# A change to a kernel

A Trainium2 kernel in raw Bass. Each change is traced through the code before it is run; then its result is given, and at the end why.

## The inputs

From the reference program:

~~~python
D_MODEL = 1024
BATCH = 1
SEQ = 512
DEPTH = 2
HEAD_DIM = 64
BLOCK = 128
A_HEADS = 8
A_KV = 2
WINDOW = 128
B_HEADS = 8
B_KV = 2
GRID_W = 64
C_WIDTH = 512
C_GROUPS = 4
C_GROUP_DIM = C_WIDTH // C_GROUPS
CHUNK = 128
N_BRANCH = 3
BRANCH_WIDTH = 512
ROPE_THETA = 10000.0
MEM_LEN = 256
X_HEADS = 4
X_HEAD_DIM = 128
X_WIDTH = X_HEADS * X_HEAD_DIM
D_FF = 2816
CONV_W = 3
ALPHA = (2 * DEPTH) ** 0.25
BETA = (8 * DEPTH) ** -0.25
LN_EPS = 1e-5
RMS_EPS = 1e-6
A_Q_W = A_HEADS * HEAD_DIM
A_KV_W = A_KV * HEAD_DIM
B_Q_W = B_HEADS * HEAD_DIM
B_KV_W = B_KV * HEAD_DIM
IN_SIZES = (A_Q_W, A_KV_W, A_KV_W, B_Q_W, B_KV_W, B_KV_W, 2 * C_WIDTH, N_BRANCH * D_MODEL)
D_IN = sum(IN_SIZES)
EPS = 1e-6
D_FF_2 = 4 * D_MODEL
N_EVEN = (DEPTH + 1) // 2
N_ODD = DEPTH // 2
BLOCK_Q = 128
REL_BUCKETS = 32
REL_MAX_DIST = 128
N_BIAS_HEADS = 8
SSD_D_INNER = D_MODEL
SSD_HEAD_DIM = 64
SSD_HEADS = SSD_D_INNER // SSD_HEAD_DIM
SSD_GROUPS = 4
SSD_STATE = 128
SSD_CONV = 4
RET_HEADS = 4
def setup_inputs(seed=0):
    out = dict(first_inputs(seed))
    for name, value in second_inputs(seed + 1).items():
        if name != "x":
            out[name + "_2"] = value
    return out
def setup_inputs(seed=0):
    import zlib
    import numpy as np
    out = dict(_drawn_inputs(seed))
    spreads = {}
    factors = {'b_gate': 4.392,
     'a_sink': 24.671,
     'b_q_gain': 8.0,
     'b_k_gain': 8.0,
     'c_ln_g': 8.0,
     'c_ln_b': 8.0,
     'c_bs': 8.0,
     'f_conv_b': 4.881,
     'e_conv_b_2': 5.837,
     'e_D_2': 16.477,
     'o_sinks_2': 8.0}
    for name, (base, spread) in spreads.items():
        noise = np.random.default_rng([zlib.crc32(name.encode()), seed]).standard_normal(out[name].shape)
        drawn = base * np.exp(spread * noise) if base else spread * noise
        out[name] = jnp.asarray(drawn.astype(out[name].dtype))
    for name, factor in factors.items():
        out[name] = (out[name] * factor).astype(out[name].dtype)
    return out
~~~

## The kernel

This version passes the check below. Parts that the changes do not touch are left out, as marked.

~~~python
from contextlib import ExitStack
import math
import numpy as np
import concourse.bass as bass
from concourse import mybir
ALU = mybir.AluOpType
ACT = mybir.ActivationFunctionType
AX = mybir.AxisListType.X
F32 = mybir.dt.float32
F32R = mybir.dt.float32r
ds = bass.ds
P = 128
S = 512
D = 1024
KD = D // P
NB = S // P
DEPTH = 2
# ... lines 18 to 24 left out
NEG = -1.0e30
# ... lines 26 to 31 left out
CONSTS = ["ident", "ones", "mean", "pair", "rotA", "rotB", "rotC", "dup0", "dup1", "tri", "flip",
          "row0", "row1", "row2", "row3"]
def constants():
# ... lines 35 to 49 left out
    mats = np.stack([c[n] for n in CONSTS], 1).astype(np.float32)
# ... lines 51 to 58 left out
    ropes = []
# ... lines 60 to 62 left out
    ropes = np.stack(ropes, 1)
    band = np.zeros((P, 3 * P), np.float32)
    j = np.arange(3 * P)
    band[np.abs(i[:, None] - (j[None] - P)) > P] = NEG
    diag = np.where(i[None] >= i[:, None], 0.0, NEG).astype(np.float32)
# ... lines 68 to 80 left out
class Seen:
    def __init__(self, sems):
        self.count = {}
        self.step = {}
        for sem_name, step in sems:
            self.count[sem_name] = 0
            self.step[sem_name] = step
    def __call__(self, sem_name, times=1):
        self.count[sem_name] += self.step[sem_name] * times
        return self.count[sem_name]
def build(nc, a, out, bias_dram):
    ctx = ExitStack()
    with ctx:
# ... lines 94 to 98 left out
        X = sb("x_t", [P, KD, S])
        XH = sb("x_high", [P, KD, S], F32R)
        XL = sb("x_low", [P, KD, S], F32R)
        T = sb("tiles", [P, TT, S])
        R = sb("split_tiles", [P, RT, S], F32R)
        MAT = sb("mats", [P, len(CONSTS), P])
        M = {n: MAT[:, i, :] for i, n in enumerate(CONSTS)}
        mask = sb("mask", [P, 3 * P])
        diag = sb("diag", [P, P])
        zero = sb("zero", [P, 1])
        prm = sb("params", [P, 400])
        st = sb("stats", [P, 64])
        T2 = sb("work", [P, 8, S])
        scale_rows = sb("scales", [P, P])
        MD = sb("modulations", [P, 96])
        c_wide = sb("c_columns", [P, KD, 32])
        G = ctx.enter_context(nc.psum_tensor("gemm", [P, 2, S], F32))
        Q = ctx.enter_context(nc.psum_tensor("scores", [P, 4, S], F32))
# ... lines 117 to 123 stand in the diff
            sem[f"w_landed{i}"] = s_
        class Engine:
            def __init__(self, kind, eng, waits):
                self.kind, self.eng = kind, eng
                self.ticks = {n: 0 for n in names}
                self.landed = [0] * WRING
# ... lines 130 to 136 stand in the diff
                self.seen = Seen([(n, 16 if "landed" in n or n == "out_stored" else 1) for n in waits])
            def tick(self, name, by=1):
                self.ticks[name] += by
                return self.ticks[name]
        def pick(src, idx):
            return src[:, idx:idx + 1, :]
        def fetch(me, w, n, cols):
# ... lines 144 to 146 left out
            if me.sp:
                if me.raw_free[s] is not None:
                    me.sp.wait_ge(sem[me.raw_free[s][0]], me.raw_free[s][1])
                me.sp.dma_start(W32[:, s, 0:n].rearrange("p (k n) -> p k n", n=cols), w).then_inc(w_landed[s], 16)
            return s, me.landed[s]
        def unit(me, w, K, src, bank, cols=P, N=S, ready=None, begin=True, end=True):
            n = K * cols
            s, landed = fetch(me, w, n, cols)
# ... lines 155 to 159 left out
            if me.pool:
# ... lines 161 to 165 left out
                me.pool.tensor_tensor(WL[:, h, 0:n], W32[:, s, 0:n], WH[:, h, 0:n].bitcast(F32),
                                      ALU.subtract).then_inc(sem["w_split"], 1)
# ... lines 168 to 177 left out
                        me.pe.wait_ge(sem["dve_step"], ready[k])
# ... lines 179 to 183 left out
        def unit_pair(me, weights, K, src, ready):
            slots, made = [], []
            for w in weights:
# ... lines 187 to 194 left out
                if me.pool:
# ... lines 196 to 200 left out
                    me.pool.tensor_tensor(WL[:, h, 0:K * P], W32[:, s, 0:K * P], WH[:, h, 0:K * P].bitcast(F32),
                                          ALU.subtract).then_inc(sem["w_split"], 1)
# ... lines 203 to 209 left out
                    me.pe.wait_ge(sem["dve_step"], ready[k])
# ... lines 211 to 227 left out
        def gemm(me, w, K, count, src, evac, N=S):
# ... lines 229 to 234 left out
        def wcols(w, lead, k0, K, c0, cols=P):
# ... lines 236 to 241 left out
        def split_tiles(me, z, hi, lo):
            if me.kind == "dve":
                me.eng.sem_inc(sem["dve_to_act"], 1)
                me.eng.wait_ge(sem["act_to_dve"], me.seen("act_to_dve"))
                me.eng.tensor_tensor(lo, z, hi.bitcast(F32), ALU.subtract).then_inc(sem["dve_done"], 1)
                me.eng.wait_ge(sem["dve_done"], me.seen("dve_done"))
            if me.kind == "act":
                me.eng.wait_ge(sem["dve_to_act"], me.seen("dve_to_act"))
                me.eng.activation(hi, z, ACT.Copy).then_inc(sem["act_done"], 1)
                me.eng.wait_ge(sem["act_done"], me.seen("act_done"))
                me.eng.sem_inc(sem["act_to_dve"], 1)
        def mm(me, o, l, r, start=True, stop=True):
            return me.eng.matmul(o, l, r, start=start, stop=stop)
        def dve(me, name, *args, **kw):
            if me.kind == "dve":
                fn = {"tt": me.eng.tensor_tensor, "ts": me.eng.tensor_scalar, "stt": me.eng.scalar_tensor_tensor,
                      "cp": me.eng.tensor_copy, "rec": me.eng.reciprocal, "max": me.eng.reduce_max}[name]
                fn(*args, **kw).then_inc(sem["dve_done"], 1)
                me.dve.wait_ge(sem["dve_done"], me.seen("dve_done"))
# ... lines 261 to 268 left out
                me.dve.sem_inc(sem["dve_to_pe"], 1)
                me.dve.wait_ge(sem["pe_to_dve"], me.seen("pe_to_dve"))
            if me.pe:
                me.pe.wait_ge(sem["dve_to_pe"], me.seen("dve_to_pe"))
                calls().then_inc(sem["pe_to_dve"], 1)
        def rstd(me, src, dst, scale, eps):
            if me.dve:
                me.dve.tensor_scalar(dst, src, scale, eps, ALU.mult, ALU.add).then_inc(sem["dve_done"], 1)
                me.dve.wait_ge(sem["dve_done"], me.seen("dve_done"))
                me.dve.sem_inc(sem["dve_to_act"], 1)
                me.dve.wait_ge(sem["act_to_dve"], me.seen("act_to_dve"))
            if me.act:
                me.act.wait_ge(sem["dve_to_act"], me.seen("dve_to_act"))
                me.act.activation(dst, dst, ACT.Sqrt).then_inc(sem["act_done"], 1)
                me.act.wait_ge(sem["act_done"], me.seen("act_done"))
                me.act.sem_inc(sem["act_to_dve"], 1)
            if me.dve:
                me.dve.reciprocal(dst, dst).then_inc(sem["dve_done"], 1)
                me.dve.wait_ge(sem["dve_done"], me.seen("dve_done"))
        def norm(me, z, dst, g, b=None, sq=None, center=True, eps=1e-5, n=KD, ratio=1.0, parts=None):
# ... lines 289 to 292 left out
                    me.dve.tensor_scalar(T[:, 23, :], O[:, 0, :], ratio, None, ALU.mult).then_inc(sem["dve_done"], 1)
                    me.dve.wait_ge(sem["dve_done"], me.seen("dve_done"))
# ... lines 295 to 298 left out
                                             ALU.subtract).then_inc(sem["dve_done"], 1)
                        me.eng.wait_ge(sem["dve_done"], me.seen("dve_done"))
                    me.eng.sem_inc(sem["dve_to_act"], 1)
            if me.kind == "act":
                for k in range(n):
                    me.eng.wait_ge(sem["dve_to_act"], me.seen("dve_to_act"))
# ... lines 305 to 309 left out
                last.then_inc(sem["pe_to_dve"], 1)
            if me.kind == "dve":
                me.eng.wait_ge(sem["pe_to_dve"], me.seen("pe_to_dve"))
# ... lines 313 to 315 left out
                    me.eng.tensor_tensor(dst[:, k, :], z[:, k, :], T[:, 23, :], ALU.mult).then_inc(sem["dve_done"], 1)
                    me.eng.wait_ge(sem["dve_done"], me.seen("dve_done"))
                    if g is not None:
                        me.eng.sem_inc(sem["dve_to_act"], 1)
            if me.kind == "act" and g is not None:
                for k in range(n):
                    me.eng.wait_ge(sem["dve_to_act"], me.seen("dve_to_act"))
                    bias = 0.0 if b is None else b[:, k:k + 1]
                    me.eng.activation(dst[:, k, :], dst[:, k, :], ACT.Identity, bias=bias,
                                      scale=g[:, k:k + 1]).then_inc(sem["act_done"], 1)
                    me.eng.wait_ge(sem["act_done"], me.seen("act_done"))
                    if parts is not None:
                        me.eng.activation(parts[0][:, k, :], dst[:, k, :], ACT.Copy).then_inc(sem["act_done"], 1)
                        me.eng.wait_ge(sem["act_done"], me.seen("act_done"))
                    me.eng.sem_inc(sem["act_to_dve"], 1)
            if me.kind == "dve" and g is not None:
                for k in range(n):
                    me.eng.wait_ge(sem["act_to_dve"], me.seen("act_to_dve"))
                    if parts is not None:
                        me.eng.tensor_tensor(parts[1][:, k, :], dst[:, k, :], parts[0][:, k, :].bitcast(F32),
                                             ALU.subtract).then_inc(sem["dve_done"], 1)
                        me.eng.wait_ge(sem["dve_done"], me.seen("dve_done"))
# ... lines 338 to 340 left out
                    me.dve.sem_inc(sem["dve_to_pe"], 1)
                    me.dve.wait_ge(sem["pe_to_dve"], me.seen("pe_to_dve"))
                if me.pe:
                    me.pe.wait_ge(sem["dve_to_pe"], me.seen("dve_to_pe"))
                    mm(me, Q[:, 0, :], M[rot], t[:, k, :]).then_inc(sem["pe_to_dve"], 1)
                if me.dve:
                    me.dve.tensor_tensor(tmp, Q[:, 0, :], sin, ALU.mult).then_inc(sem["dve_done"], 1)
                    me.dve.wait_ge(sem["dve_done"], me.seen("dve_done"))
                    me.dve.tensor_tensor(t[:, k, :], t[:, k, :], cos, ALU.mult).then_inc(sem["dve_done"], 1)
                    me.dve.wait_ge(sem["dve_done"], me.seen("dve_done"))
                    me.dve.tensor_tensor(t[:, k, :], t[:, k, :], tmp, ALU.add).then_inc(sem["dve_done"], 1)
                    me.dve.wait_ge(sem["dve_done"], me.seen("dve_done"))
        def to_natural(me, src, dst, nb=NB):
# ... lines 354 to 358 left out
                me.dve.sem_inc(sem["dve_to_pe"], 1)
                me.dve.wait_ge(sem["pe_to_dve"], me.seen("pe_to_dve"))
            if me.pe:
                me.pe.wait_ge(sem["dve_to_pe"], me.seen("dve_to_pe"))
                calls().then_inc(sem["pe_to_dve"], 1)
            if me.dve:
                me.dve.tensor_copy(dst,
                                   Q[:, 0, 0:nb * P].rearrange('p (c f) -> p c f', c=nb)).then_inc(sem["dve_done"], 1)
                me.dve.wait_ge(sem["dve_done"], me.seen("dve_done"))
        def softmax(me, maps, nk, scale, bias, pm, sink=None, nmap=4):
# ... lines 369 to 374 left out
                                                ALU.add).then_inc(sem["dve_done"], 1)
                    me.dve.wait_ge(sem["dve_done"], me.seen("dve_done"))
            if me.kind == "dve":
                me.eng.reduce_max(mx, logits[:, 0:nmap, :], AX).then_inc(sem["dve_done"], 1)
                me.eng.wait_ge(sem["dve_done"], me.seen("dve_done"))
                if sink is not None:
                    me.eng.tensor_tensor(mx, mx, sink, ALU.max).then_inc(sem["dve_done"], 1)
                    me.eng.wait_ge(sem["dve_done"], me.seen("dve_done"))
                    me.eng.tensor_tensor(sk, sink, mx, ALU.subtract).then_inc(sem["dve_done"], 1)
                    me.eng.wait_ge(sem["dve_done"], me.seen("dve_done"))
                me.eng.tensor_scalar(mx, mx, -inner, None, ALU.mult).then_inc(sem["dve_done"], 1)
                me.eng.wait_ge(sem["dve_done"], me.seen("dve_done"))
# ... lines 387 to 391 left out
            if me.dve:
                me.dve.sem_inc(sem["dve_to_act"], 1)
                me.dve.wait_ge(sem["act_to_dve"], me.seen("act_to_dve"))
            if me.act:
                me.act.wait_ge(sem["dve_to_act"], me.seen("dve_to_act"))
                for args, kw in calls:
                    me.act.activation(*args, **kw).then_inc(sem["act_done"], 1)
                    me.act.wait_ge(sem["act_done"], me.seen("act_done"))
                me.act.sem_inc(sem["act_to_dve"], 1)
            if me.kind == "dve":
                if sink is not None:
                    me.eng.tensor_tensor(sm, sm, sk, ALU.add).then_inc(sem["dve_done"], 1)
                    me.eng.wait_ge(sem["dve_done"], me.seen("dve_done"))
                me.eng.reciprocal(sm, sm).then_inc(sem["dve_done"], 1)
# ... lines 406 to 424 left out
        def gqa(me, qt, kdup, vn, first, nk_of, bias_of, sink, dst_h, dst_l, blk, g, fill=None):
# ... lines 426 to 461 left out
            split_tiles(me, o, hi, lo)
        def load(me, *pairs):
            if me.kind == "dve":
                me.eng.sem_inc(sem["dve_to_sp"], 1)
                me.eng.wait_ge(sem["in_landed"], me.seen("in_landed", len(pairs)))
            if me.kind == "sp":
                me.eng.wait_ge(sem["dve_to_sp"], me.seen("dve_to_sp"))
                for dst, src in pairs:
                    with nc.allow_non_contiguous_dma(reason="small parameter columns"):
                        me.eng.dma_start(dst, src).then_inc(sem["in_landed"], 16)
# ... lines 472 to 476 left out
        def dup_keys(me, src, dst):
            def calls():
                for g in range(2):
                    last = mm(me, Q[:, g, :], M[f"dup{g}"], src)
# ... lines 481 to 485 left out
                me.pe.wait_ge(sem["dve_to_pe"], me.seen("dve_to_pe"))
                calls().then_inc(sem["pe_to_dve"], 1)
            if me.dve:
                me.dve.tensor_copy(dst, Q[:, 0:2, :]).then_inc(sem["dve_done"], 1)
                me.dve.wait_ge(sem["dve_done"], me.seen("dve_done"))
# ... lines 491 to 499 stand in the diff
        c_act = prm[:, 320:328]
        def mod_unit(me, l, i, free):
            which, piece, k = i // 24, i % 24 // KD, i % KD
            half = (i // KD) % 2
            s_, landed = fetch(me, a["mod_w_2"][l, which][k * P:(k + 1) * P, piece * D:(piece + 1) * D]
# ... lines 505 to 507 left out
            if me.pe:
# ... lines 509 to 511 left out
                for j in range(4):
                    last = mm(me, O[32 * j:32 * j + 32, half, 0:256], c_wide[:, k, :],
# ... lines 514 to 516 left out
        def mod_out(me, l, i, read):
            half, n = (i // KD) % 2, 48 * l + 8 * (i // KD)
            kept, turned, made = me.tick("dve_step"), me.tick("pe_step"), me.tick("dve_step")
# ... lines 520 to 522 left out
            if me.pe:
                me.pe.wait_ge(sem["dve_step"], kept)
                for h in range(2):
                    last = me.pe.transpose(Q[:, 0, h * P:(h + 1) * P], T[:, 2, h * P:(h + 1) * P], M["ident"])
                last.then_inc(sem["pe_step"], 1)
            if me.dve:
                me.dve.wait_ge(sem["pe_step"], turned)
# ... lines 530 to 534 left out
            return R[:, k % 12, :], R[:, 12 + k % 12, :]
        def conv_ffn(me, l):
            c = PRM[l]
            start = me.tick("dve_step")
            if me.dve:
                me.dve.wait_ge(sem["dve_step"], start - 1)
# ... lines 541 to 553 stand in the diff
                if i < 48:
                    read = mod_unit(me, l, i, mods["made"].get(i // KD - 2, start))
                    mods["read"] = read if i % KD == KD - 1 else None
                    mods["i"] += 1
            def convolved(q, half, done):
                b, acc = half, T2[:, 2 * (q % 2) + half, :]
                tile, o = q + half * (D_FF // P), G[:, half, :]
                kc = [c["conv_k"][:, tile + 44 * j:tile + 44 * j + 1] for j in range(3)]
                first = me.tick("act_step")
                if me.act:
# ... lines 564 to 566 left out
                    me.act.activation(acc, o, ACT.Identity, bias=c["f_conv_b"][:, tile:tile + 1],
                                      scale=kc[1]).then_inc(sem["act_step"], 1)
                left, right = me.tick("dve_step"), me.tick("dve_step")
                if me.dve:
                    me.dve.wait_ge(sem["act_step"], first)
                    me.dve.scalar_tensor_tensor(acc[:, 1:S], o[:, 0:S - 1], kc[0], acc[:, 1:S], ALU.mult,
                                                ALU.add).then_inc(sem["dve_step"], 1)
                    me.dve.wait_ge(sem["dve_step"], left)
                    me.dve.scalar_tensor_tensor(acc[:, 0:S - 1], o[:, 1:S], kc[2], acc[:, 0:S - 1], ALU.mult,
# ... lines 576 to 578 left out
            def gated(q, ready):
# ... lines 580 to 591 left out
                if me.act:
# ... lines 593 to 595 left out
                    me.act.activation(hi, h, ACT.Copy).then_inc(sem["act_step"], 1)
                low[q] = me.tick("dve_step")
                if me.dve:
                    me.dve.wait_ge(sem["act_step"], high[q])
                    me.dve.tensor_tensor(lo, h, hi.bitcast(F32), ALU.subtract).then_inc(sem["dve_step"], 1)
# ... lines 601 to 638 left out
        def mean_part(me, j, added):
# ... lines 640 to 643 left out
            if me.pe:
                me.pe.wait_ge(sem["dve_step"], added)
                if j == KD - 1:
                    mm(me, O[:, 0, :], M["mean"], X[:, j, :], False, True).then_inc(sem["pe_step"], 1)
        def centred_norm(me, g, b, fills):
# ... lines 649 to 652 left out
            for j in range(KD):
                moved.append(me.tick("dve_step"))
                if me.dve:
                    me.dve.tensor_tensor(X[:, j, :], X[:, j, :], O[:, 0, :], ALU.subtract).then_inc(sem["dve_step"], 1)
            fills[0]()
            for j in range(KD):
                squared = me.tick("act_step")
                if me.act:
                    me.act.wait_ge(sem["dve_step"], moved[j])
                    me.act.activation(sq[j], X[:, j, :], ACT.Square).then_inc(sem["act_step"], 1)
# ... lines 663 to 727 left out
        def memory_turn(me, k):
            hi, lo = mem_tile(k)
            bank = k % 4
            flipped, high = me.tick("pe_step"), me.tick("act_step")
# ... lines 732 to 739 left out
            if me.act:
                me.act.wait_ge(sem["pe_step"], flipped)
                me.act.activation(hi, Q[:, bank, 0:MEM], ACT.Copy).then_inc(sem["act_step"], 1)
            me.memory_low[k] = me.tick("dve_step")
            if me.dve:
                me.dve.wait_ge(sem["act_step"], high)
                me.dve.tensor_tensor(lo, Q[:, bank, 0:MEM], hi.bitcast(F32), ALU.subtract).then_inc(sem["dve_step"], 1)
        def cross(me, l):
# ... lines 748 to 752 left out
            def keys(first, last):
                for j in range(first, last):
# ... lines 755 to 757 left out
                    if me.act:
                        me.act.wait_ge(sem["unit_done"], done)
                        me.act.activation((Kx if j < 4 else Vr)[:, j % 4 // 2, j % 2 * MEM:j % 2 * MEM + MEM],
                                          G[:, j % 2, 0:MEM], ACT.Copy).then_inc(sem["act_step"], 1)
# ... lines 762 to 765 left out
            for j in range(4):
                done = first_two[j] if j < 2 else unit(me, wcols(a["x_wq"], l, 0, KD, j * P), KD, xs, j % 2)
                kept_q[j] = me.tick("act_step")
                if me.act:
                    me.act.wait_ge(sem["unit_done"], done)
                    me.act.activation(Qx[:, j, :], G[:, j % 2, :], ACT.Copy).then_inc(sem["act_step"], 1)
                me.bank_freed[j % 2] = ("act_step", kept_q[j])
                if j == 2:
                    for h in range(4):
                        flipped = me.tick("pe_step")
# ... lines 776 to 783 left out
                        if me.act:
                            me.act.wait_ge(sem["pe_step"], flipped)
                            me.act.activation(Vn[:, h, :, :], Q[:, h, 0:MEM].rearrange("p (b f) -> p b f", b=2),
                                              ACT.Copy).then_inc(sem["act_step"], 1)
            scored, made_exp, scaled, turned, kept, split = {}, {}, {}, {}, {}, {}
            def scores(i):
                pr, blk = i // 4, i % 4
                scored[i] = me.tick("pe_step")
                if me.pe:
                    me.pe.wait_ge(sem["act_step"], max(kept_q[3], v_made[3], kept.get(i - 4, 0)))
# ... lines 794 to 825 left out
            def turn_over(i):
# ... lines 827 to 834 left out
                if me.act:
                    me.act.wait_ge(sem["pe_step"], turned[i])
                    me.act.activation(T2[:, 4 + i % 4, :], Q[:, i % 4, :], ACT.Copy).then_inc(sem["act_step"], 1)
            def values(i):
                pr, blk = i // 4, i % 4
                o = O[:, i % 2, 0:2 * P].rearrange("p (m q) -> p m q", m=2)
                valued, high = me.tick("pe_step"), me.tick("act_step")
                hi = R[:, 4 + 2 * pr:6 + 2 * pr, blk * P:(blk + 1) * P]
                lo = R[:, 16 + 2 * pr:18 + 2 * pr, blk * P:(blk + 1) * P]
                if me.pe:
                    me.pe.wait_ge(sem["act_step"], kept[i])
# ... lines 846 to 852 left out
                if me.act:
                    me.act.wait_ge(sem["pe_step"], valued)
                    me.act.activation(hi, o, ACT.Copy).then_inc(sem["act_step"], 1)
                split[i] = me.tick("dve_step")
                if me.dve:
                    me.dve.wait_ge(sem["act_step"], high)
                    me.dve.tensor_tensor(lo, o, hi.bitcast(F32), ALU.subtract).then_inc(sem["dve_step"], 1)
# ... lines 860 to 869 left out
            for j in range(KD):
# ... lines 871 to 873 left out
                if me.dve:
                    me.dve.wait_ge(sem["unit_done"], done)
                    me.dve.wait_ge(sem["act_step"], me.x_done)
                    me.dve.scalar_tensor_tensor(X[:, j, :], X[:, j, :], ALPHA, G[:, j % 2, :], ALU.mult,
                                                ALU.add).then_inc(sem["dve_step"], 1)
# ... lines 879 to 910 stand in the diff
            Aq, Ak, Av = T[:, 0:4, :], T[:, 4:6, :], T[:, 6, :].rearrange("p (c f) -> p c f", c=NB)
            Bq, Bk, Bv = T[:, 9:13, :], T[:, 13:15, :], T[:, 15, :].rearrange("p (c f) -> p c f", c=NB)
            cosA, sinA, cosB, sinB = T[:, 7, :], T[:, 8, :], T[:, 20, :], T[:, 21, :]
            V, U = T[:, 16:20, :], T[:, 9:13, :]
            mg = T[:, 16:24, :]
            vn = T2[:, 4:8, :].rearrange("p g (c f) -> p g c f", c=NB)
            wsT, wsr, cbs = T[:, 13, :], T[:, 14, :], T[:, 15, :]
# ... lines 918 to 924 stand in the diff
                me.pe.wait_ge(sem["dve_step"], fresh)
            if me.act:
                me.act.wait_ge(sem["dve_step"], fresh)
            def gelu_unit(n, dst, bank, done=None):
                done = done or unit(me, zi(n), KD, xs, bank)
# ... lines 930 to 935 left out
            def rope_in(bank, done, dst, cos, sin, tmp, gain, after):
                turned, kept = me.tick("dve_step"), me.tick("dve_step")
                if me.dve:
                    me.dve.wait_ge(sem["unit_done"], done)
                    if after is not None:
                        me.dve.wait_ge(sem["pe_step"], after)
                    if gain is None:
# ... lines 943 to 949 left out
                me.bank_freed[bank] = ("dve_step", kept)
                return turned, kept
            def rope_turn(rot, parts, dst, tmp, free, copied=None):
                turned, kept = parts
                ready = me.tick("pe_step")
                if me.pe:
                    me.pe.wait_ge(sem["dve_step"], max(turned, free))
                    if copied is not None:
                        me.pe.wait_ge(sem["act_step"], copied)
                    mm(me, O[:, 1, :], M[rot], tmp).then_inc(sem["pe_step"], 1)
                made = me.tick("dve_step")
                if me.dve:
                    me.dve.wait_ge(sem["dve_step"], kept)
# ... lines 963 to 989 left out
            for j in range(4):
                moved = me.tick("dve_step")
                if me.dve:
                    me.dve.tensor_tensor(V[:, j, :], V[:, j, :], T[:, 22, :],
                                         ALU.subtract).then_inc(sem["dve_step"], 1)
# ... lines 995 to 1001 left out
            if me.pe:
                me.pe.wait_ge(sem["tables"], me.tables_in[l])
# ... lines 1004 to 1006 left out
            if me.act:
                me.act.wait_ge(sem["pe_step"], w_turned)
                me.act.activation(wsT, Q[:, 0, :], ACT.Copy).then_inc(sem["act_step"], 1)
# ... lines 1010 to 1033 left out
            for j in range(4):
# ... lines 1035 to 1038 left out
                if me.act:
                    me.act.wait_ge(sem["dve_step"], scaled)
                    me.act.activation(V[:, j, :], V[:, j, :], ACT.Identity, bias=c["c_ln_b"][:, j:j + 1],
                                      scale=c["c_ln_g"][:, j:j + 1]).then_inc(sem["act_step"], 1)
# ... lines 1043 to 1046 left out
            if me.act:
                me.act.wait_ge(sem["unit_done"], done)
                me.act.activation(T2[:, 3, :], G[:, 1, :], ACT.Copy).then_inc(sem["act_step"], 1)
# ... lines 1050 to 1063 left out
            if me.act:
                me.act.wait_ge(sem["pe_step"], dup_a)
                me.act.activation(Ak, Q[:, 2:4, :], ACT.Copy).then_inc(sem["act_step"], 1)
                me.act.wait_ge(sem["pe_step"], av_t)
                me.act.activation(T[:, 6, :], Q[:, 1, :], ACT.Copy).then_inc(sem["act_step"], 1)
            g_u.append(gelu_unit(13, U[:, 1, :], 1))
            vn_made = []
            for g in range(4):
                turned = me.tick("pe_step")
# ... lines 1073 to 1092 left out
            for g in range(4):
# ... lines 1094 to 1103 left out
                high, low = me.tick("act_step"), me.tick("dve_step")
# ... lines 1105 to 1112 left out
            scored, turned, kept, valued, split, biased_at, made_exp, diag_made = {}, {}, {}, {}, {}, {}, {}, {}
# ... lines 1114 to 1138 left out
            def peak(s):
                blk, pr, g, kb, nkb = place(s)
                nk, at = nkb * P, 8 * (s % 2)
# ... lines 1142 to 1174 left out
            def inverse(s):
                at = 8 * (s % 2)
# ... lines 1177 to 1208 left out
            def values(s):
# ... lines 1210 to 1222 left out
                high = me.tick("act_step")
# ... lines 1224 to 1355 left out
            def after_unit(s):
# ... lines 1357 to 1389 left out
                elif s == 7:
                    flipped, v_made = me.tick("pe_step"), me.tick("act_step")
# ... lines 1392 to 1426 left out
            for d in range(KD):
                done = branch_unit(1, d, d % 2)
                branch_in(1, d, done, d % 2)
                high, low = me.tick("act_step"), me.tick("dve_step")
                if me.act:
                    me.act.wait_ge(sem["unit_done"], pending[37])
                    me.act.wait_ge(sem["dve_step"], merged[d])
                    me.act.activation(XH[:, d, :], mg[:, d, :], ACT.Copy).then_inc(sem["act_step"], 1)
                if me.dve:
                    me.dve.wait_ge(sem["act_step"], high)
                    me.dve.tensor_tensor(XL[:, d, :], mg[:, d, :], XH[:, d, :].bitcast(F32),
                                         ALU.subtract).then_inc(sem["dve_step"], 1)
# ... lines 1439 to 1464 left out
        def colsp(ap):
            return ap.rearrange("(t p) -> p t", p=P)
# ... lines 1467 to 1485 left out
        def sandwich_out(me):
            norm(me, Y, Y, gc[:, 8:16], sq=T[:, 0:8, :], center=False, eps=1e-6)
            if me.dve:
                me.dve.tensor_tensor(X[:], X[:], Y, ALU.add).then_inc(sem["dve_done"], 1)
# ... lines 1490 to 1499 left out
        def mlp(me, layer):
# ... lines 1501 to 1510 left out
            def relu2(q, b, done):
                r, h, (hi, lo) = T2[:, q % 4, :], T2[:, 4 + q % 2, :], ring(q)
                relu, high = me.tick("act_step"), me.tick("act_step")
# ... lines 1514 to 1523 left out
                if me.dve:
# ... lines 1525 to 1527 left out
                    me.dve.wait_ge(sem["act_step"], high)
                    me.dve.tensor_tensor(lo, h, hi.bitcast(F32), ALU.subtract).then_inc(sem["dve_step"], 1)
# ... lines 1530 to 1534 left out
            def down(first, last):
                if me.pe:
                    me.pe.wait_ge(sem["dve_step"], low[last - 1])
                for j in range(KD):
# ... lines 1539 to 1543 left out
                    if me.dve:
                        me.dve.wait_ge(sem["unit_done"], done)
                        if before is None:
# ... lines 1547 to 1563 left out
                me.dve.wait_ge(sem["dve_step"], added[KD - 1])
        def causal_blocks():
            return [(cs, cl) for cs in range(NB) for cl in range(cs, NB)]
        def ssd(me):
            w = a["e_w_in_2"][0]
# ... lines 1569 to 1575 stand in the diff
                 (gn, colsp(a["e_ssd_norm_2"][0])))
            def conv(j, o):
                t = T[:, j:j + 1, :]
                kc = [cw[:, j + 16 * q:j + 16 * q + 1] for q in range(4)]
                o3 = o.unsqueeze(1)
                if me.dve:
# ... lines 1582 to 1584 left out
                for d in (1, 2, 3):
                    if me.dve:
                        me.dve.scalar_tensor_tensor(t[:, :, d:S], o3[:, :, 0:S - d], kc[3 - d], t[:, :, d:S], ALU.mult,
# ... lines 1588 to 1590 left out
            if me.dve:
                me.dve.sem_inc(sem["dve_to_act"], 1)
                me.dve.wait_ge(sem["act_to_dve"], me.seen("act_to_dve"))
            if me.act:
                me.act.wait_ge(sem["dve_to_act"], me.seen("dve_to_act"))
                me.act.activation(T[:, 0:16, :], T[:, 0:16, :], ACT.Silu).then_inc(sem["act_done"], 1)
                me.act.wait_ge(sem["act_done"], me.seen("act_done"))
                me.act.sem_inc(sem["act_to_dve"], 1)
            dtT, dAT, acsT = T2[0:16, 0, :], T2[0:16, 1, :], T2[0:16, 3, :]
            for j in range(2):
                done = unit(me, w[j * 512:(j + 1) * 512, 3 * D:3 * D + 16].rearrange("(k p) n -> p k n", p=P), 4,
                            lambda k: xs(4 * j + k), j, cols=16)
# ... lines 1603 to 1610 left out
            if me.dve:
# ... lines 1612 to 1615 left out
                me.dve.sem_inc(sem["dve_to_act"], 1)
                me.dve.wait_ge(sem["act_to_dve"], me.seen("act_to_dve"))
            if me.act:
                me.act.wait_ge(sem["dve_to_act"], me.seen("dve_to_act"))
                me.act.activation(T2[0:16, 1, :], T2[0:16, 1, :], ACT.Exp).then_inc(sem["act_done"], 1)
                me.act.wait_ge(sem["act_done"], me.seen("act_done"))
                me.act.activation(alog[0:16, :], alog[0:16, :], ACT.Exp).then_inc(sem["act_done"], 1)
                me.act.wait_ge(sem["act_done"], me.seen("act_done"))
                me.act.sem_inc(sem["act_to_dve"], 1)
            if me.dve:
                me.dve.tensor_scalar(T2[0:16, 1, :], T2[0:16, 1, :], 1.0, None, ALU.add).then_inc(sem["dve_done"], 1)
                me.dve.wait_ge(sem["dve_done"], me.seen("dve_done"))
                me.dve.sem_inc(sem["dve_to_act"], 1)
                me.dve.wait_ge(sem["act_to_dve"], me.seen("act_to_dve"))
            if me.act:
                me.act.wait_ge(sem["dve_to_act"], me.seen("dve_to_act"))
                me.act.activation(T2[0:16, 1, :], T2[0:16, 1, :], ACT.Ln).then_inc(sem["act_done"], 1)
                me.act.wait_ge(sem["act_done"], me.seen("act_done"))
                me.act.sem_inc(sem["act_to_dve"], 1)
# ... lines 1635 to 1693 left out
            for g in range(4):
# ... lines 1695 to 1709 left out
                for cs in range(NB):
                    if me.dve:
                        me.dve.tensor_copy(CBm[:, cs, cs * P:S], Q[:, cs, cs * P:S]).then_inc(sem["dve_done"], 1)
# ... lines 1713 to 1720 left out
                for t in range(2):
# ... lines 1722 to 1773 left out
                    xt = T[:, ds(g * 2 + t, 1), :]
# ... lines 1775 to 1795 left out
        def bias_rows(me):
            sp = me.kind == "sp"
# ... lines 1798 to 1818 left out
        def toeplitz(me, tiles, v, heads, off, n):
# ... lines 1820 to 1823 left out
            def turned():
# ... lines 1825 to 1836 left out
        def diff(me):
            w = a["e_w_in_2"][0]
            sp = me.kind == "sp"
# ... lines 1840 to 1943 left out
        def retention(me):
            w = a["o_w_in_2"][0]
            sp = me.kind == "sp"
# ... lines 1947 to 1960 left out
            def pair(hp, last_pair):
                for i in range(2):
# ... lines 1963 to 2006 left out
                    if me.dve:
                        me.dve.sem_inc(sem["dve_to_act"], 1)
                        me.dve.wait_ge(sem["act_to_dve"], me.seen("act_to_dve"))
                    if me.act:
                        me.act.wait_ge(sem["dve_to_act"], me.seen("dve_to_act"))
                        me.act.activation(T[:, B + 4:B + 6, :], T[:, B + 4:B + 6, :],
                                          ACT.Silu).then_inc(sem["act_done"], 1)
                        me.act.wait_ge(sem["act_done"], me.seen("act_done"))
                        me.act.sem_inc(sem["act_to_dve"], 1)
# ... lines 2016 to 2033 left out
        def sliding(me):
            w = a["o_w_in_2"][0]
            sp = me.kind == "sp"
# ... lines 2037 to 2054 left out
        def from_second(me):
            cur[0] = me
            if me.dve:
                me.dve.wait_ge(sem["dve_step"], me.x_ready[-1])
# ... lines 2059 to 2074 left out
        def program(me):
            sp = me.kind == "sp"
            if me.kind == "dve":
                me.eng.memset(zero[:], 0.0).then_inc(sem["dve_done"], 1)
                me.eng.wait_ge(sem["dve_done"], me.seen("dve_done"))
# ... lines 2080 to 2115 stand in the diff
            from_second(me)
            for b in range(NB):
                def ot():
                    for k in range(KD):
                        last = me.eng.transpose(Q[:, k // 4, (k % 4) * P:(k % 4 + 1) * P],
                                                X[:, k, b * P:(b + 1) * P], M["ident"])
# ... lines 2122 to 2131 left out
            if me.kind == "dve":
                me.eng.sem_inc(sem["dve_to_sp"], 1)
            if sp:
                me.eng.wait_ge(sem["dve_to_sp"], me.seen("dve_to_sp"))
                me.eng.dma_start(out[0].rearrange("(b p) n -> p b n", p=P),
                                 T[:, 0:8, :].rearrange("p (b k) n -> p b (k n)", b=NB)).then_inc(sem["out_stored"], 16)
# ... lines 2138 to 2140 left out
        def _(eng):
            program(Engine("sp", eng, ["dve_to_sp", "out_stored"]))
# ... lines 2143 to 2176 left out
~~~

## The check

Each version is built for the chip and then run in the instruction-level simulator with its race detector on. The run must end, and the outputs must be finite and agree with the reference within bounds. A version can fail by a data race, a semaphore race, a deadlock, NaN or inf, wrong values, a read of memory that it has not written, or a refusal by the build. The simulator fills memory that was never written with NaN and refuses most reads of bytes that still belong to an earlier tile. The race detector takes semaphore waits and drains, with what follows from them, as order. Queue order serves between TensorE's matmuls and transposes, except in the row-tile case below; on another engine it does not order a compute instruction's write after an earlier compute instruction's read, whatever the distance. It also counts as data races, when nothing orders them, two engines on one PSUM bank and 32-partition quadrant, reads included; two matmuls from different row tiles of one tiling mode into one bank and quadrant; and two Pool instructions in which different Q7 cores both read or both write the same 16 partitions, the cores being counted from each operand's start partition. A wait on an engine's compute instruction covers its earlier compute instructions. Most reads of SBUF or PSUM bytes last written under another tensor's name are refused, padding included.

## Change 1, to the kernel above

~~~diff
--- before.py
+++ after.py
@@ -117,7 +117,7 @@
         O = ctx.enter_context(nc.psum_tensor("outs", [P, 2, S], F32))
         names = ["w_read", "w_split", "unit_done", "bank_free", "pe_to_dve", "dve_to_pe", "dve_to_act", "act_to_dve",
                  "act_to_pe", "dve_done", "act_done", "pool_done", "in_landed", "dve_to_sp", "out_stored",
-                 "dve_to_pool", "dve_step", "act_step", "pe_step", "params", "tables"]
+                 "dve_to_pool", "dve_step", "act_step", "pe_step", "params", "tables", "x_landed0", "x_landed1", "mats_landed", "c_landed"]
         sem = {n: ctx.enter_context(nc.semaphore(n)) for n in names}
         w_landed = [ctx.enter_context(nc.semaphore(f"w_landed{i}")) for i in range(WRING)]
         for i, s_ in enumerate(w_landed):
@@ -130,7 +130,7 @@
                 self.raw_free = [None] * WRING
                 self.loads, self.units = 0, 0
                 self.bank_freed = [None, None]
-                self.params_in, self.tables_in = {}, {}
+                self.params_in, self.tables_in, self.rows_in = {}, {}, {}
                 self.x_ready, self.x_done = None, 0
                 self.sp, self.pool, self.act, self.dve, self.pe = (eng if kind == k else None for k in
                                                                    ("sp", "pool", "act", "dve", "pe"))
@@ -491,9 +491,10 @@
         PRM = []
         for l in range(DEPTH):
             whole, at, PRM_l = sb(f"layer_params{l}", [P, 266]), 0, {}
+            PRM_l["all"] = whole
             for n, w_ in (("b_gate", 24), ("c_ln_g", 4), ("c_ln_b", 4), ("ln1_g", 8), ("ln1_b", 8), ("ln2_g", 8),
-                          ("ln2_b", 8), ("ln3_g", 8), ("ln3_b", 8), ("f_conv_b", 44), ("gains", 2), ("sink", 8),
-                          ("conv_k", 132)):
+                          ("ln2_b", 8), ("ln3_g", 8), ("ln3_b", 8), ("f_conv_b", 44), ("conv_k", 132), ("gains", 2),
+                          ("sink", 8)):
                 PRM_l[n] = whole[:, at:at + w_]
                 at += w_
             PRM.append(PRM_l)
@@ -541,13 +542,15 @@
                 me.dve.sem_inc(sem["dve_step"], 1)
             if me.act:
                 me.act.wait_ge(sem["dve_step"], start)
-            if l + 1 < DEPTH:
-                layer_params(me, l + 1, start)
             mul = {}
             high, low, gone = {}, {}, {}
             mods = {"i": 0, "made": {}, "read": None}
             def extra():
                 i = mods["i"]
+                if l + 1 < DEPTH and 4 <= i < 13:
+                    layer_rows(me, l + 1, me.sp, i - 4, start)
+                if l + 1 < DEPTH and i == 20:
+                    layer_columns(me, l + 1)
                 if mods["read"] is not None:
                     mods["made"][i // KD - 1] = mod_out(me, l, i - 1, mods["read"])
                     mods["read"] = None
@@ -879,32 +882,49 @@
                 me.bank_freed[j % 2] = ("dve_step", added)
                 mean_part(me, j, added)
             centred_norm(me, c["ln2_g"], c["ln2_b"], (lambda: None, lambda: None, lambda: None))
-        def layer_params(me, l, after):
-            c, sp = PRM[l], me.kind == "sp"
-            cols = ("b_gate", "c_ln_g", "c_ln_b", "ln1_g", "ln1_b", "ln2_g", "ln2_b", "ln3_g", "ln3_b", "f_conv_b")
-            me.params_in[l] = me.tick("params", 16 * (len(cols) + 8))
-            me.tables_in[l] = me.tick("tables", 16 * 4)
-            if me.sp:
-                with nc.allow_non_contiguous_dma(reason="small parameter columns"):
-                    if after is not None:
-                        me.sp.wait_ge(sem["dve_step"], after)
-                    me.sp.dma_start(T[:, 14, :].rearrange("p (g j) -> p g j", g=4),
-                                    a["c_ws"][l].rearrange("g i j -> i g j")).then_inc(sem["tables"], 16)
-                    me.sp.dma_start(T[:, 15, :], a["c_bs"][l:l + 1].rearrange("a g i -> a (g i)")
-                                    .broadcast_to([P, S])).then_inc(sem["tables"], 16)
-                    me.sp.dma_start(T[:, 7:9, :], a["ropes"][:, 0:2, :]).then_inc(sem["tables"], 16)
-                    me.sp.dma_start(T[:, 20:22, :], a["ropes"][:, 2:4, :]).then_inc(sem["tables"], 16)
-                    for n in cols:
-                        me.sp.dma_start(c[n], a[n][l].rearrange("(t p) -> p t", p=P)).then_inc(sem["params"], 16)
-                    for q, n in enumerate(("b_q_gain", "b_k_gain")):
-                        for h in range(2):
-                            me.sp.dma_start(c["gains"][64 * h:64 * h + 64, q:q + 1],
-                                            a[n][l:l + 1].rearrange("a p -> p a")).then_inc(sem["params"], 16)
-                    me.sp.dma_start(c["sink"], a["a_sink"][l:l + 1].broadcast_to([P, 8])).then_inc(sem["params"], 16)
-                    for j in range(3):
-                        me.sp.dma_start(c["conv_k"][:, 44 * j:44 * j + 44],
-                                        a["f_conv_k"][l, j].rearrange("(t p) -> p t", p=P)
-                                        ).then_inc(sem["params"], 16)
+        COLS = (("b_gate", 0, 24), ("c_ln_g", 24, 4), ("c_ln_b", 28, 4), ("ln1_g", 32, 8), ("ln1_b", 40, 8),
+                ("ln2_g", 48, 8), ("ln2_b", 56, 8), ("ln3_g", 64, 8), ("ln3_b", 72, 8), ("f_conv_b", 80, 44))
+        staged = T[:, 3, 0:3 * P].rearrange("p (t n) -> p t n", t=3)
+        def layer_rows(me, l, eng, part, after):
+            if part == 0:
+                me.tables_in[l], me.rows_in[l] = me.tick("tables", 16 * 4), me.tick("params", 16 * 17)
+            if eng is None:
+                return
+            if part == 0:
+                if after is not None:
+                    eng.wait_ge(sem["dve_step"], after)
+                eng.dma_start(T[:, 14, :].rearrange("p (g j) -> p g j", g=4),
+                              a["c_ws"][l].rearrange("g i j -> i g j")).then_inc(sem["tables"], 16)
+                eng.dma_start(T[:, 15, :], a["c_bs"][l:l + 1].rearrange("a g i -> a (g i)")
+                              .broadcast_to([P, S])).then_inc(sem["tables"], 16)
+            if part == 1:
+                eng.dma_start(T[:, 7:9, :], a["ropes"][:, 0:2, :]).then_inc(sem["tables"], 16)
+                eng.dma_start(T[:, 20:22, :], a["ropes"][:, 2:4, :]).then_inc(sem["tables"], 16)
+            if 2 <= part < 7:
+                for n, at, count in COLS[2 * part - 4:2 * part - 2]:
+                    eng.dma_start(staged[at:at + count, 0, :],
+                                  a[n][l].rearrange("(t p) -> t p", p=P)).then_inc(sem["params"], 16)
+            if part == 7:
+                taps = a["f_conv_k"][l].rearrange("j (t p) -> (j t) p", p=P)
+                eng.dma_start(staged[:, 1, :], taps[0:P]).then_inc(sem["params"], 16)
+                eng.dma_start(staged[0:4, 2, :], taps[P:P + 4]).then_inc(sem["params"], 16)
+                eng.dma_start(PRM[l]["sink"], a["a_sink"][l:l + 1].broadcast_to([P, 8])).then_inc(sem["params"], 16)
+            if part == 8:
+                for q, n in enumerate(("b_q_gain", "b_k_gain")):
+                    for h in range(2):
+                        eng.dma_start(staged[4 + q:5 + q, 2, 64 * h:64 * h + 64],
+                                      a[n][l:l + 1]).then_inc(sem["params"], 16)
+        def layer_columns(me, l):
+            turned, me.params_in[l] = me.tick("pe_step"), me.tick("dve_step")
+            if me.pe:
+                me.pe.wait_ge(sem["params"], me.rows_in[l])
+                for t, n in ((0, 124), (1, P), (2, 6)):
+                    last = me.pe.transpose(Q[:, 1, (0, 124, 252)[t]:(0, 124, 252)[t] + n], staged[0:n, t, :],
+                                           M["ident"][0:n, 0:n])
+                last.then_inc(sem["pe_step"], 1)
+            if me.dve:
+                me.dve.wait_ge(sem["pe_step"], turned)
+                me.dve.tensor_copy(PRM[l]["all"][:, 0:258], Q[:, 1, 0:258]).then_inc(sem["dve_step"], 1)
         def mixer(me, l):
             c = PRM[l]
             zi = lambda n: wcols(a["w_in"], l, 0, KD, n * P)
@@ -918,7 +938,8 @@
             nsink, rq = st[:, 48:56], st[:, 16:48].rearrange("p (b h) -> p b h", b=NB)
             fresh = me.tick("dve_step")
             if me.dve:
-                me.dve.wait_ge(sem["params"], me.params_in[l])
+                me.dve.wait_ge(sem["params"], me.rows_in[l])
+                me.dve.wait_ge(sem["dve_step"], me.params_in[l])
                 me.dve.wait_ge(sem["tables"], me.tables_in[l])
                 me.dve.tensor_scalar(nsink, c["sink"], -1.0, None, ALU.mult).then_inc(sem["dve_step"], 1)
             if me.pe:
@@ -1569,7 +1590,7 @@
             sp = me.kind == "sp"
             cw, cb_, dtb, alog, dsk, gn = (pc[:, 0:64], pc[:, 64:80], pc[:, 80:81], pc[:, 81:82], pc[:, 82:90],
                                            pc[:, 90:98])
-            load(me, *[(cw[:, 16 * j:16 * j + 16], colsp(a["e_conv_w_2"][0, j])) for j in range(4)],
+            load(me, (diag[:], a["diag"]), *[(cw[:, 16 * j:16 * j + 16], colsp(a["e_conv_w_2"][0, j])) for j in range(4)],
                  (cb_, colsp(a["e_conv_b_2"][0])), (dtb[0:16, :], a["e_dt_bias_2"][0:1].rearrange("a h -> h a")),
                  (alog[0:16, :], a["e_A_log_2"][0:1].rearrange("a h -> h a")),
                  *[(dsk[64 * h:64 * h + 64, :], a["e_D_2"][0:1, h::2].broadcast_to([64, 8])) for h in range(2)],
@@ -2080,36 +2101,59 @@
                 me.eng.sem_inc(sem["dve_to_pool"], 1)
             if me.kind == "pool":
                 me.eng.wait_ge(sem["dve_to_pool"], me.seen("dve_to_pool"))
-            load(me, (MAT[:], a["mats"] if sp else None), (mask[:], a["band"] if sp else None),
-                 (diag[:], a["diag"] if sp else None), (c_act, a["c_2"][0].rearrange("(t p) -> p t", p=P)),
-                 (T2[:].rearrange("p (b k) n -> p b (k n)", b=NB),
-                  a["x"][0].rearrange("(b p) n -> p b n", p=P) if sp else None))
-            layer_params(me, 0, None)
-            if me.dve:
-                me.dve.sem_inc(sem["dve_to_act"], 1)
-                me.dve.wait_ge(sem["act_to_dve"], me.seen("act_to_dve"))
+            if me.sp:
+                for h in range(2):
+                    me.sp.dma_start(T2[:, 4 * h:4 * h + 4, :],
+                                    a["x"][0][:, 512 * h:512 * h + 512].rearrange("(b p) n -> p b n", p=P)
+                                    ).then_inc(sem[f"x_landed{h}"], 16)
             if me.act:
-                me.act.wait_ge(sem["dve_to_act"], me.seen("dve_to_act"))
-                me.act.activation(c_act, c_act, ACT.Silu).then_inc(sem["act_done"], 1)
-                me.act.wait_ge(sem["act_done"], me.seen("act_done"))
-                me.act.sem_inc(sem["act_to_dve"], 1)
-            dve(me, "cp", c_wide[:], c_act.unsqueeze(2).broadcast_to([P, KD, 32]))
+                me.act.dma_start(MAT[:], a["mats"]).then_inc(sem["mats_landed"], 16)
+                with nc.allow_non_contiguous_dma(reason="one column of eight"):
+                    me.act.dma_start(c_act, a["c_2"][0].rearrange("(t p) -> p t", p=P)).then_inc(sem["c_landed"], 16)
+                me.act.dma_start(mask[:], a["band"]).then_inc(sem["c_landed"], 16)
+            for part in range(9):
+                layer_rows(me, 0, me.act, part, None)
+            me.x_ready, copied, marked = [], [], {}
+            def low_part(k):
+                me.x_ready.append(me.tick("dve_step"))
+                if me.dve:
+                    me.dve.wait_ge(sem["act_step"], marked[k])
+                    me.dve.tensor_tensor(XL[:, k, :], X[:, k, :], XH[:, k, :].bitcast(F32),
+                                         ALU.subtract).then_inc(sem["dve_step"], 1)
             for k in range(KD):
-                def xt():
+                flipped, kept, high = me.tick("pe_step"), me.tick("dve_step"), me.tick("act_step")
+                bank = 2 + k % 2
+                if me.pe:
+                    if k % 4 == 0:
+                        me.pe.wait_ge(sem[f"x_landed{k // 4}"], 16)
+                    if k == 0:
+                        me.pe.wait_ge(sem["mats_landed"], 16)
+                    if k >= 2:
+                        me.pe.wait_ge(sem["dve_step"], copied[k - 2])
                     for b in range(NB):
-                        last = me.eng.transpose(Q[:, 0, b * P:(b + 1) * P],
-                                                T2[:, 2 * b + k // 4, (k % 4) * P:(k % 4 + 1) * P], M["ident"])
-                    return last
-                if me.dve:
-                    me.dve.sem_inc(sem["dve_to_pe"], 1)
-                    me.dve.wait_ge(sem["pe_to_dve"], me.seen("pe_to_dve"))
-                if me.pe:
-                    me.pe.wait_ge(sem["dve_to_pe"], me.seen("dve_to_pe"))
-                    xt().then_inc(sem["pe_to_dve"], 1)
-                if me.dve:
-                    me.dve.tensor_copy(X[:, k, :], Q[:, 0, :]).then_inc(sem["dve_done"], 1)
-                    me.dve.wait_ge(sem["dve_done"], me.seen("dve_done"))
-            split_tiles(me, X[:], XH[:], XL[:])
+                        last = me.pe.transpose(Q[:, bank, b * P:(b + 1) * P],
+                                               T2[:, 4 * (k // 4) + b, (k % 4) * P:(k % 4 + 1) * P], M["ident"])
+                    last.then_inc(sem["pe_step"], 1)
+                if me.dve:
+                    me.dve.wait_ge(sem["pe_step"], flipped)
+                    me.dve.tensor_copy(X[:, k, :], Q[:, bank, :]).then_inc(sem["dve_step"], 1)
+                if me.act:
+                    me.act.wait_ge(sem["dve_step"], kept)
+                    me.act.activation(XH[:, k, :], X[:, k, :], ACT.Copy).then_inc(sem["act_step"], 1)
+                copied.append(kept)
+                if k >= 1:
+                    low_part(k - 1)
+                marked[k] = high
+            low_part(KD - 1)
+            layer_columns(me, 0)
+            silu, wide = me.tick("act_step"), me.tick("dve_step")
+            if me.act:
+                me.act.wait_ge(sem["c_landed"], 32)
+                me.act.activation(c_act, c_act, ACT.Silu).then_inc(sem["act_step"], 1)
+            if me.dve:
+                me.dve.wait_ge(sem["c_landed"], 32)
+                me.dve.wait_ge(sem["act_step"], silu)
+                me.dve.tensor_copy(c_wide[:], c_act.unsqueeze(2).broadcast_to([P, KD, 32])).then_inc(sem["dve_step"], 1)
             if True:
                 for l in range(DEPTH):
                     first_layer(me, l)
~~~

### Trace

1. Hunks in order.
 - `names` gains `x_landed0`, `x_landed1`, `mats_landed`, `c_landed`.
 - `rows_in` is added beside `params_in`.
 - `PRM_l["all"]` is added, and `conv_k` moves ahead of `gains` and `sink`.
 - `conv_ffn` drops `layer_params`. `extra` now calls `layer_rows` at i = 4..12 and `layer_columns` at i = 20.
 - `layer_params` becomes `layer_rows` (DMAs into T slots 14, 15, 7:9, 20:22, staging in T slot 3) and `layer_columns` (PE into Q bank 1, DVE out).
 - `mixer` waits on `rows_in`, then on `params_in` as a `dve_step` value.
 - `ssd` loads `diag`.
 - The start of `program` is rewritten: x by SP, the rest by ACT, transposes through Q banks 2 and 3, a per-tile split, and `c_act`/`c_wide` at the end.

2. Column offsets. Widths 24+4+4+8·6+44 give 124, so `conv_k` is 124:256, `gains` 256:258, `sink` 258:266. COLS has `f_conv_b` at 80 with 44 rows, ending at 124. The transposes have n = 124, 128, 6 and outputs 0:124, 124:252, 252:258. Taps are `"j (t p) -> (j t) p"`: 3·44 = 132 rows, with row 44j+t matching column 44j+t. Rows 0..127 go to `staged[:,1]` and 128..131 to `staged[0:4,2]`. Gains sit on rows 4 and 5, each filled in two halves of 64, so they land at columns 256 and 257. The copy 0:258 leaves `sink` to its own DMA. Every value has its place.

3. Are all read staging bytes written? Parts 2..6 take COLS[0:2] through COLS[8:10], all ten, filling rows 0..123 of slot t=0. Slot 1 has 128 rows. Slot 2 has rows 0..5. The PE reads exactly `staged[0:n, t, :]`. No unwritten row is read.

4. Increment counts. `params`: ten columns, two tap pieces, one sink, four gains = 17, so 272 per layer; the code ticks `16 * 17`. `tables`: two in part 0 and two in part 1 = 4, matching `16 * 4`. The waits are on the full totals, 272 and 544 for `params`, which the Trainium skill's DMA page requires, since intermediate values do not say which bytes landed.

5. Can layer 1's DMA increments satisfy layer 0's waits? Part 0 for layer 1 waits on `dve_step` >= `start`, on the in-order SP sequencer. DVE reaches `start` after its own waits in mixer 0 and after PE's wait on 272, through `turned`. PE's `tables` wait in mixer 0 precedes `w_turned`, used by ACT and later work. Nothing mixes.

6. Are the transposes legal? `in` is [n,128], identity [n,n], output [128,n], all F32 from SBUF to PSUM, within one 2 KiB bank (258·4 = 1032 bytes). The third has 6 rows and the first two need the full height; all start at row 0, so there are no different row tiles of one tiling mode. The PSUM page of the Trainium skill says clearing touches bits and not data, so the second transpose leaves the first's columns intact.

7. Start loop, x. The DMA for h writes `T2[:, 4h:4h+4, :]`, with slot 4h+b holding rows b·128+p and columns 512h... The transpose for k reads slot 4(k//4)+b, columns (k%4)·128. For k = 0: slots 0..3, columns 0:128. For k = 5: slots 4..7, columns 128:256, features 640..767. For k = 7: columns 384:512. Waits: `x_landed0` at k=0, `x_landed1` at k=4, each 16, one DMA each; `mats_landed` 16 at k=0.

8. Start loop, `dve_step` numbering from a base b. k=0: kept = b+1. k=1: kept = b+2, then `low_part(0)` takes b+3. k=2: kept = b+4, low(1) = b+5. k=7: kept = b+14, low(6) = b+15, then low(7) = b+16. DVE issues copy then low part in the same order. Is `marked[k-1]` set before its use? It is set at the end of trip k-1, and the last after trip 7. PE waits `copied[k-2]` before reusing bank 2+k%2: at k=2 it waits b+1, the copy out of bank 2.

9. Cross-engine order per tile. ACT waits `kept` before reading X; DVE waits `marked[k]` before reading XH, which also covers its own earlier copy of X. `x_ready[k]` is the `dve_step` tick of XL, and `unit` waits on `sem["dve_step"], ready[k]`, so the PE sees both parts. `from_second` already uses `x_ready[-1]` as such a value. How mixer treats the former None is left out; a list of eight ticks fits its printed use.

10. Could the new queue arrangement deadlock? ACT issues MAT, c, mask and the layer 0 rows with no wait (`after` None). SP issues x first, then weights. PE waits on x, mats and DVE; DVE on PE and, in `low_part`, on ACT through `marked[k]`; ACT on `kept`. In `layer_columns(0)` PE waits on DMAs that ACT issued before its loop. At layer 1, SP reaches parts 0..8 at i = 4..12, before PE's wait at i = 20. Closed by program order.

11. PSUM banks. At layer 0, Q bank 1 is new while DVE may still read bank 3: different banks. DVE's read of bank 1 precedes `fresh`, which PE awaits in mixer. In `conv_ffn`, PE's `params` wait follows DMAs issued after `start`, putting earlier readers of Q bank 1 in cross behind it. `mod_out` uses Q bank 0 and T slot 2 at i = 8, 16, 24, 32, 40 and 48, never i = 20. Whether left-out lines of `conv_ffn` touch Q bank 1 or T slot 3 is not shown; printed ones use G, O, T2, R.

12. T slot 3. Layer 0: fresh memory, DMA writes, PE reads, DVE waits `turned` before mixer writes `Aq`. Layer 1: DMAs come after `start`, behind mixer and cross work, and the reader finishes before mixer 1. The four table destinations only move later, behind the same `start`.

13. `c_act` and `mask`. Both DMAs raise `c_landed`, and ACT and DVE wait for 32, the total. Silu in place on ACT, DVE waits `silu`, then writes `c_wide`; PE reads it in `mod_unit` after later `dve_step` waits. `wide` is not stored, but the tick matches its instruction.

14. `diag` is now first written inside `ssd`. Does the first model read it? Its mask is `band`; printed mixer lines name no `diag[:]`, only a dictionary `diag_made`. The printed causal work begins in `ssd`. `load` counts one more pair on both DVE and SP through `len(pairs)`. An earlier reader in left-out lines cannot be tested.

15. `mask` and MAT lost the old common DVE wait. PE awaits MAT itself; DVE has it through `pe_step`. DVE and ACT await mask, and PE starts mixer behind `fresh`. `rows_in` is set on every engine, since the tick stands before `if eng is None`.

16. Weighing. No printed line yields a fault. The riskiest new access is the layer 1 staging in T slot 3 with its turn through Q bank 1 inside `conv_ffn`; it is closed by `eng.wait_ge(sem["dve_step"], after)` and `me.pe.wait_ge(sem["params"], me.rows_in[l])`. The remaining doubt is unseen users of those places and of `diag`. The forecast is a pass.

Verdict before the run: it passes the check (chance of passing: 82 in 100).

### Result

The version passed the check. It also gave the right result on a Trainium2 chip.

## Why change 1 passed

A near version failed with a data race:

~~~text
PsumBankConflict: PSUM bank conflict (core 0): Activation READ(scores) and the earlier DVE READ(scores) both use PSUM bank 4, partitions 0-31, and nothing orders them: the earlier instruction is DVE instruction #2 and engine Activation is only synchronized with DVE instructions through #0.
Prior Instruction I-8008 : DVE TensorCopy wait:S[pe_step]>=1 out=[dt.float32@x_t_set:[[4096, 128], [1, 512]]] in=[dt.float32@scores_set+1024:[[2048, 128], [1, 512]]]  update:S[dve_step]++1
[cut]
~~~

From that version to this one:

~~~diff
--- before.py
+++ after.py
@@ -2114,5 +2114,11 @@
             for part in range(9):
                 layer_rows(me, 0, me.act, part, None)
-            me.x_ready = []
+            me.x_ready, copied, marked = [], [], {}
+            def low_part(k):
+                me.x_ready.append(me.tick("dve_step"))
+                if me.dve:
+                    me.dve.wait_ge(sem["act_step"], marked[k])
+                    me.dve.tensor_tensor(XL[:, k, :], X[:, k, :], XH[:, k, :].bitcast(F32),
+                                         ALU.subtract).then_inc(sem["dve_step"], 1)
             for k in range(KD):
                 flipped, kept, high = me.tick("pe_step"), me.tick("dve_step"), me.tick("act_step")
@@ -2124,20 +2130,20 @@
                         me.pe.wait_ge(sem["mats_landed"], 16)
                     if k >= 2:
-                        me.pe.wait_ge(sem["dve_step"], me.x_ready[k - 2])
+                        me.pe.wait_ge(sem["dve_step"], copied[k - 2])
                     for b in range(NB):
                         last = me.pe.transpose(Q[:, bank, b * P:(b + 1) * P],
                                                T2[:, 4 * (k // 4) + b, (k % 4) * P:(k % 4 + 1) * P], M["ident"])
                     last.then_inc(sem["pe_step"], 1)
-                if me.act:
-                    me.act.wait_ge(sem["pe_step"], flipped)
-                    me.act.activation(XH[:, k, :], Q[:, bank, :], ACT.Copy).then_inc(sem["act_step"], 1)
                 if me.dve:
                     me.dve.wait_ge(sem["pe_step"], flipped)
                     me.dve.tensor_copy(X[:, k, :], Q[:, bank, :]).then_inc(sem["dve_step"], 1)
-                me.x_ready.append(me.tick("dve_step"))
-                if me.dve:
-                    me.dve.wait_ge(sem["act_step"], high)
-                    me.dve.tensor_tensor(XL[:, k, :], Q[:, bank, :], XH[:, k, :].bitcast(F32),
-                                         ALU.subtract).then_inc(sem["dve_step"], 1)
+                if me.act:
+                    me.act.wait_ge(sem["dve_step"], kept)
+                    me.act.activation(XH[:, k, :], X[:, k, :], ACT.Copy).then_inc(sem["act_step"], 1)
+                copied.append(kept)
+                if k >= 1:
+                    low_part(k - 1)
+                marked[k] = high
+            low_part(KD - 1)
             layer_columns(me, 0)
             silu, wide = me.tick("act_step"), me.tick("dve_step")
~~~

The place most easily broken is the start loop, where each transposed tile in Q bank 2 or 3 must become `X`, `XH` and `XL`. Here DVE alone reads the bank: `me.dve.tensor_copy(X[:, k, :], Q[:, bank, :])`. ACT issues `me.act.wait_ge(sem["dve_step"], kept)` and then reads `X[:, k, :]` in SBUF. `low_part` subtracts from `X` too, after `marked[k]`. PE reuses the bank at k >= 2 behind `copied[k - 2]`, which is DVE's copy, the bank's only read.

The near version let ACT and DVE both wait for `flipped` and then both read `Q[:, bank, :]`. Its message names the k = 0 pair: a DVE TensorCopy waiting for `pe_step` >= 1, reading `scores_set+1024` into the start of `x_t_set`, against an ACT read of `scores`. Offset 1024 is slot 2 of `scores`. With `gemm` taking banks 0 and 1, that is PSUM bank 4, as printed. The ACT instruction is likely the copy into `XH[:, 0, :]`.

The deciding rule stands in the check's text and on the Trainium skill's PSUM page: two engines on one bank and quadrant conflict, reads against reads included. The page reports error 1004 and mostly wrong reads when such accesses overlap. The near version on a chip is not run.

The trace in hindsight. The forecast was right. Steps 8 and 9 decided it: the recounted `dve_step` values (b+1, b+2, b+4, b+14, b+16), `copied[k-2]` for the bank, and "ACT waits `kept` before reading X". They did not say that this leaves one PSUM reader per bank, and step 16 ranked the staging in T slot 3 as the riskiest access instead.

One step has a slip that does not change its conclusion. Step 14 says `load` counts the extra pair on both DVE and SP through `len(pairs)`, but only the DVE branch uses `len(pairs)`; SP loops over `pairs` and issues one DMA, with its own increment of 16, for each.

Steps 9, 11, 14 and 16 left doubts on left-out lines: how mixer takes the list, other users of Q bank 1 and T slot 3 in `conv_ffn`, and an earlier reader of `diag`. The pass shows that none of them breaks this version under the check, and the chip run gave the right result.

To carry over. When a change makes several engines consume a fresh matmul or transpose result, list every engine that reads that PSUM bank and quadrant and look for a wait between each pair, reads included. A shared wait on the producer does not order the readers.
